# A change to a kernel

A Trainium2 kernel in Tile. Each change is traced through the code before it is run; then its result is given, and at the end why.

## The inputs

From the reference program:

~~~python
D_MODEL = 1024
BATCH = 1
SEQ = 1024
DEPTH = 1
N_MIXERS = 2
N_HGRN_LAYERS = (DEPTH + N_MIXERS - 1) // N_MIXERS
N_ATTN_LAYERS = (DEPTH - 1 + N_MIXERS - 1) // N_MIXERS
HGRN_HEAD_DIM = 128
HGRN_HEADS = D_MODEL // HGRN_HEAD_DIM
HGRN_CHUNK = 64
ATTN_HEADS = 16
ATTN_HEAD_DIM = D_MODEL // ATTN_HEADS
DILATED_GROUPS = ((128, 1), (512, 4), (2048, 16))
N_GROUPS = len(DILATED_GROUPS)
ATTN_BLOCK = 128
MLP_HIDDEN = 4 * D_MODEL
NORM_EPS = 1e-6
MIX_WIDTH = D_MODEL
CONV_WIDTH = MIX_WIDTH // 2
CONV_GROUPS = 8
CONV_K = 3
RET_WIDTH = MIX_WIDTH - CONV_WIDTH
RET_HEADS = 4
RET_HEAD_DIM = RET_WIDTH // RET_HEADS
RET_CHUNK = 128
ROPE_BASE = 10000.0
D_FF = 4 * D_MODEL
IN_COLS = 3 * CONV_WIDTH + 4 * RET_WIDTH
_drawn_inputs = setup_inputs
def setup_inputs(seed=0):
    out = dict(first_inputs(seed))
    for name, value in second_inputs(seed + 1).items():
        if name != "x":
            out[name + "_2"] = value
    return out
def setup_inputs(seed=0):
    import zlib
    import numpy as np
    out = dict(_drawn_inputs(seed))
    spreads = {}
    factors = {'hgrn_out_norm': 3.254, 'ret_norm_g_2': 3.215, 'norm_mlp': 2.721, 'conv_norm_g_2': 2.883}
    for name, (base, spread) in spreads.items():
        noise = np.random.default_rng([zlib.crc32(name.encode()), seed]).standard_normal(out[name].shape)
        drawn = base * np.exp(spread * noise) if base else spread * noise
        out[name] = __import__('jax').numpy.asarray(drawn.astype(out[name].dtype))
    for name, factor in factors.items():
        out[name] = (out[name] * factor).astype(out[name].dtype)
    return out
~~~

## The kernel

This version passes the check below. Parts that the changes do not touch are left out, as marked.

~~~python
from collections import defaultdict, deque
from contextlib import ExitStack
import numpy as np
import concourse.bacc as bacc
import concourse.bass as bass
import concourse.tile as tile
from concourse import mybir
from concourse.bass_utils import run_bass_kernel_spmd
F32 = mybir.dt.float32
F32R = mybir.dt.float32r
I32 = mybir.dt.int32
U8 = mybir.dt.uint8
AF = mybir.ActivationFunctionType
ALU = mybir.AluOpType
MUL, ADD, SUB, MAX = ALU.mult, ALU.add, ALU.subtract, ALU.max
AX = mybir.AxisListType
P = 128
T = 1024
D = 1024
KT = 8
HALF = 512
NCH = 8
EPS = 1e-6
HEAD_SCALE = float(np.float32(128.0) ** np.float32(-0.5))
N_SLOTS = 51
N_TMP = 6
N_LOOK = 2
N_SLABS = 204
LEVELS = (1, 2, 4, 8, 16, 32, 64)
C_IDENT, C_ONES = 0, 128
C_NMIX, C_NMLP, C_NFIN, C_LB, C_ONORM, C_N1, C_N2, C_FIN = (256 + 8 * i for i in range(8))
C_CW, C_CG, C_RG, C_ZETA, C_BLK = 320, 332, 336, 340, 344
C_N = 346
class Slots:
    def __init__(self, pool, n):
        self.pool = pool
        self.ready = deque(range(n))
        self.where = {}
        self.count = 0
    def get(self, name, dt=F32, shape=(P, T)):
        i = self.ready.popleft()
        self.count += 1
        t = self.pool.tile(list(shape), dt, tag=f"s{i}", name=f"{name}_{self.count}")
        self.where[id(t)] = (i, t)
        return t
    def put(self, *tiles):
        for t in tiles:
            self.ready.append(self.where.pop(id(t))[0])
class Kernel:
    def __init__(self, tc, ctx, x, w, consts, masks, tab, out):
        self.tc, self.nc = tc, tc.nc
        self.x_dram, self.w_dram, self.c_dram = x, w, consts
        self.m_dram, self.tab_dram, self.out_dram = masks, tab, out
        cp = ctx.enter_context(tc.tile_pool(name="consts", bufs=1))
        self.cp = cp
        self.sm = ctx.enter_context(tc.tile_pool(name="small", bufs=2))
        self.tp = ctx.enter_context(tc.tile_pool(name="tmp", bufs=N_TMP))
        self.slots = Slots(ctx.enter_context(tc.tile_pool(name="slots", bufs=1)), N_SLOTS)
        self.acc = ctx.enter_context(tc.tile_pool(name="acc", bufs=4, space=bass.MemoryType.PSUM))
        self.ps2 = ctx.enter_context(tc.tile_pool(name="ps2", bufs=4, space=bass.MemoryType.PSUM))
        self.slot = 0
        self.plan = defaultdict(list)
        self.n = 0
        self.stage = {}
        self.split = {}
        self.next_load = 0
        self.next_split = 0
        self.next_use = 0
        self.look = N_LOOK
    def nm(self, s):
        self.n += 1
        return f"{s}{self.n}"
    def tmp(self, shape=(P, HALF), dt=F32):
        return self.tp.tile(list(shape), dt, tag="tmp", name=self.nm("tmp"))
    def bank(self, shape=(P, HALF)):
        return self.ps2.tile(list(shape), F32, tag="ps2", name=self.nm("ps"))
    def accb(self):
        return self.acc.tile([P, HALF], F32, tag="acc", name=self.nm("acc"))
    def col(self, i, n=1):
        return self.cs[:, i:i + n]
    def at(self, delay, fn):
        self.plan[self.slot + delay].append(fn)
    def tick(self):
        for fn in self.plan.pop(self.slot, ()):
            fn()
        self.slot += 1
    def drain(self):
        while self.plan:
            self.tick()
    def load_next(self):
        i = self.next_load
        self.next_load += 1
        t = self.slots.get("w")
        self.nc.sync.dma_start(t, self.w_dram[i])
        self.stage[i] = t
    def split_next(self):
        i = self.next_split
        self.next_split += 1
        st = self.stage.pop(i)
        hi, lo = self.split_of(st)
        self.slots.put(st)
        self.split[i] = (hi, lo)
    def split_of(self, src):
        hi = self.slots.get("hi", F32R)
        lo = self.slots.get("lo", F32R)
        self.nc.scalar.copy(hi, src)
        self.nc.vector.tensor_tensor(lo, src, hi.bitcast(F32), op=SUB)
        return hi, lo
    def use(self, n=1):
        i = self.next_use
        self.next_use += n
        while self.next_split < min(i + n, N_SLABS):
            self.split_next()
        for _ in range(self.next_split, min(i + max(n, self.look + 1), N_SLABS)):
            self.at(1, self.split_next)
        while self.next_load < min(i + max(n, self.look + 1) + 2, N_SLABS):
            self.load_next()
        return [self.split.pop(j) for j in range(i, i + n)]
    def done(self, ws):
        for hi, lo in ws:
            self.slots.put(hi, lo)
    def mm3(self, ps, ah, al, bh, bl, start, stop):
        mm = self.nc.tensor.matmul
        mm(ps, lhsT=ah, rhs=bh, start=start, stop=False)
        mm(ps, lhsT=ah, rhs=bl, start=False, stop=False)
        mm(ps, lhsT=al, rhs=bh, start=False, stop=stop)
    def unit(self, w, src, half):
        hi, lo = w
        ps = self.accb()
        tk = slice(half * HALF, (half + 1) * HALF)
        for k in range(KT):
            xh, xl = src[k]
            c = slice(k * P, (k + 1) * P)
            self.mm3(ps, hi[:, c], lo[:, c], xh[:, tk], xl[:, tk], k == 0, k == KT - 1)
            if k == 3:
                self.tick()
        self.tick()
        return ps
    def unit_b(self, ws, src, pair, ps=None):
        if ps is None:
            ps = self.accb()
        for j in range(2):
            self.col_b(ws, src, 2 * pair + j, 0, KT, ps[:, j * 256:(j + 1) * 256])
            self.tick()
        return ps
    def col_b(self, ws, src, t, first, last, ps):
        for k in range(first, last):
            hi, lo = ws[k // 4]
            xh, xl = src[k]
            c = slice((k % 4) * 256, (k % 4 + 1) * 256)
            tk = slice(t * P, (t + 1) * P)
            self.mm3(ps, xh[:, tk], xl[:, tk], hi[:, c], lo[:, c], k == 0, k == KT - 1)
    def rsqrt(self, ss, n, scale, square=False, engine=None):
        ve = engine or self.nc.vector
        ms = self.sm.tile([P, n], F32, tag=f"ms{n}", name=self.nm("ms"))
        z = self.sm.tile([P, n], F32, tag=f"z{n}", name=self.nm("z"), bufs=4)
        t = self.sm.tile([P, n], F32, tag=f"t{n}", name=self.nm("t"))
        dv = self.nc.vector
        dv.tensor_scalar(ms, ss, scale, EPS, op0=MUL, op1=ADD)
        dv.tensor_scalar(z.bitcast(I32), ms.bitcast(I32), -0.5, 1597463007.0, op0=MUL, op1=ADD)
        for _ in range(3):
# ... lines 162 to 171 left out
        return z
    def square_in(self, xt, j, half, sqs, gain=1.0, engine=None):
        tk = slice(half * HALF, (half + 1) * HALF)
        if j == 0:
            self.nc.scalar.activation(sqs[:, tk], xt[:, tk], AF.Square, scale=gain)
        else:
            s = self.tmp()
            self.nc.scalar.activation(s, xt[:, tk], AF.Square, scale=gain)
            (engine or self.nc.vector).tensor_tensor(sqs[:, tk], sqs[:, tk], s, op=ADD)
    def split_x(self, xt, gain, u, half):
        tk = slice(half * HALF, (half + 1) * HALF)
        uh, ul = u
        self.nc.scalar.activation(uh[:, tk], xt[:, tk], AF.Copy, scale=gain)
        self.nc.vector.scalar_tensor_tensor(ul[:, tk], xt[:, tk], gain, uh[:, tk].bitcast(F32), op0=MUL, op1=SUB)
    def stats(self, sqs, half):
        ps = self.bank()
        for c in range(4):
            t0 = half * HALF + c * P
            self.nc.tensor.matmul(ps[:, c:c + 1], lhsT=sqs[:, t0:t0 + P], rhs=self.col(C_ONES), start=True, stop=True)
        return ps
    def spread(self, z, n):
        b = self.tmp()
        bv = b.rearrange("p (c k) -> p c k", k=P)[:, :n]
        self.nc.vector.tensor_copy(bv, z[:, :, None].to_broadcast([P, n, P]))
        return b
    def turn(self, b):
        ps = self.bank()
        for c in range(4):
            self.nc.tensor.matmul(ps[:, c * P:(c + 1) * P], lhsT=b[:, c * P:(c + 1) * P],
                                  rhs=self.ident, start=True, stop=True)
        return ps
    def norm_rows(self, sqs, half, rb, square=False, delay=2, then=None):
        ps = self.stats(sqs, half)
        z = self.rsqrt(ps[:, :4], 4, 1.0 / D, square)
        b = self.spread(z, 4)
        def fin():
            pr = self.turn(b)
            self.nc.scalar.copy(rb[:, half * HALF:(half + 1) * HALF], pr)
            if then is not None:
                then()
        self.at(delay, fin)
        return z
    def hgrn_scan(self, h, qf, kr, f, v):
        nc, S = self.nc, self.slots
        st = {}
        a = self.a_bufs[h % 2]
        a3 = a.rearrange("p (c t) -> p c t", t=P)
        def diag():
            for g in range(2):
                ps = self.bank()
                for c in range(4):
                    t = slice((4 * g + c) * P, (4 * g + c + 1) * P)
                    nc.tensor.matmul(ps[:, c * P:(c + 1) * P], lhsT=kr[:, t], rhs=qf[:, t], start=True, stop=True)
                nc.vector.copy_predicated(a[:, g * HALF:(g + 1) * HALF], self.masks[:, 7 * 512:8 * 512], ps)
            nc.vector.tensor_tensor(qf, qf, f, op=MUL)
            st["tot"] = f
            st["tots"] = S.get("tots")
            st["off"] = 0
# ... lines 230 to 254 left out
        def krt():
            st["krt"] = t = S.get("krt")
            self.transpose7(kr, t, None)
            S.put(kr)
        def states():
            st["s"] = s = S.get("s")
            self.states7(st["krt"], v, s, lambda c: st["tot"][:, c:c + 1])
            S.put(st["krt"], st["tots"])
        def outs():
            st["o"] = self.outputs(a3, v, qf, st["s"])
            S.put(v, qf, st["s"])
            st["os"] = self.head_norm(st["o"])
        def final():
            on = self.on[h] = S.get("on")
            self.turn_heads(st["os"], on, self.col(C_ONORM + h))
            S.put(st["os"])
# ... lines 271 to 276 left out
        self.at(14, final)
    def transpose7(self, src, dst, scale):
        for g in range(2):
            n = 4 - g
            ps = self.bank()
            for c in range(n):
                t = slice((4 * g + c) * P, (4 * g + c + 1) * P)
                self.nc.tensor.transpose(ps[:, c * P:(c + 1) * P], src[:, t], self.ident)
            o = dst[:, g * HALF:g * HALF + n * P]
            if scale is None:
                self.nc.scalar.copy(o, ps[:, :n * P])
            else:
                self.nc.scalar.activation(o, ps[:, :n * P], AF.Copy, scale=scale)
# ... lines 290 to 319 left out
    def head_norm(self, banks):
        nc = self.nc
        ss = self.sm.tile([P, 8], F32, tag="ss8", name=self.nm("ss"))
        for g, ps in enumerate(banks):
# ... lines 324 to 328 left out
        for g, ps in enumerate(banks):
# ... lines 330 to 333 left out
        return os_
    def turn_heads(self, os_, on, gain):
        for g in range(2):
            ps = self.bank()
            for c in range(4):
                t = slice((4 * g + c) * P, (4 * g + c + 1) * P)
                self.nc.tensor.transpose(ps[:, c * P:(c + 1) * P], os_[:, t], self.ident)
            self.nc.scalar.activation(on[:, g * HALF:(g + 1) * HALF], ps, AF.Copy, scale=gain)
    def times_rb(self, ps, half):
        z = self.tmp()
        self.nc.vector.tensor_tensor(z, ps, self.rb[:, half * HALF:(half + 1) * HALF], op=MUL)
        return z
    def gate(self, ps, half, on, yh, yl):
        nc = self.nc
        tk = slice(half * HALF, (half + 1) * HALF)
        z = self.times_rb(ps, half)
        sg = self.tmp()
        nc.scalar.activation(sg, z, AF.Sigmoid)
        nc.vector.tensor_tensor(z, z, sg, op=MUL)
        nc.vector.tensor_tensor(z, z, on[:, tk], op=MUL)
        nc.scalar.copy(yh[:, tk], z)
        nc.vector.tensor_tensor(yl[:, tk], z, yh[:, tk].bitcast(F32), op=SUB)
    def values(self, ps, pair, vs, zs):
        for j in range(2):
            self.values1(ps[:, j * 256:(j + 1) * 256], 2 * pair + j, vs, zs[pair // 2])
    def values1(self, ps, c, vs, z):
        for i in range(2):
            self.nc.scalar.activation(vs[i][:, c * P:(c + 1) * P], ps[:, i * P:(i + 1) * P],
                                      AF.Copy, scale=z[:, c % 4:c % 4 + 1])
    def run(self):
        nc, S = self.nc, self.slots
        self.cs = self.cp.tile([P, C_N], F32, name="cs")
# ... lines 366 to 368 left out
        self.next_load = 2
        def load_x(k, half):
            tk = slice(half * HALF, (half + 1) * HALF)
            nc.sync.dma_start(x[k][:, tk], self.x_dram[k, :, tk])
        def load_w(i):
            c = slice((i % 2) * HALF, (i % 2 + 1) * HALF)
            nc.sync.dma_start(wst[i // 2][:, c], self.w_dram[i // 2][:, c])
# ... lines 376 to 398 left out
        e = sm.tile([P, 8], F32, name="lb_e")
        d = sm.tile([P, 8], F32, name="lb_d")
        self.lb = sm.tile([P, 8], F32, name="lb")
        self.omlb = sm.tile([P, 8], F32, name="omlb")
        self.c1 = sm.tile([P, 8], F32, name="c1")
# ... lines 404 to 412 left out
        sqs = S.get("sqs")
        self.rb = S.get("rb")
        self.on = [None] * 8
        zs = [None, None]
        vs = [S.get("v"), S.get("v")]
        ws = [(S.get("hi", F32R), S.get("lo", F32R)) for _ in range(2)]
# ... lines 419 to 429 left out
        self.next_split = self.next_use = 2
# ... lines 431 to 452 left out
        def second_half():
            zs[1] = self.norm_rows(sqs, 1, self.rb, delay=1)
            for p in range(2):
                self.values(bp[p], 2 + p, vs, zs)
            S.put(*x, sqs, mf)
# ... lines 458 to 501 left out
        for a in u:
            S.put(*a)
        x, u, st = self.project(y, None, C_NMLP)
        self.gg = sm.tile([P, 8], F32, name="gg")
        nc.vector.tensor_tensor(self.gg, self.col(C_NFIN, 8), self.col(C_N1, 8), op=MUL)
        x, u, st = self.mlp(x, u, st, True)
        x, u, st = self.mixer2(x, u, st)
        self.mlp(x, u, st, False)
    def project(self, y, x, gain):
        nc, S = self.nc, self.slots
        if x is None:
            x = [S.get("x") for _ in range(KT)]
            for k in range(KT):
                nc.sync.dma_start(x[k], self.x_dram[k])
        u = []
        sqs = S.get("sqs")
        r2 = S.get("r2")
        for j in range(KT):
            ws = self.use()
            for half in range(2):
                tk = slice(half * HALF, (half + 1) * HALF)
                ps = self.unit(ws[0], y, half)
                if half == 0:
                    u.append((S.get("uh", F32R), S.get("ul", F32R)))
                nc.vector.tensor_tensor(x[j][:, tk], ps, x[j][:, tk], op=ADD)
                self.split_x(x[j], self.col(gain + j), u[j], half)
                self.square_in(x[j], j, half, sqs)
            self.done(ws)
        for a in y:
            S.put(*a)
        self.at(1, lambda: self.norm_rows(sqs, 0, r2, square=True))
        def second():
            self.norm_rows(sqs, 1, r2, square=True)
            S.put(sqs)
        self.at(2, second)
        return x, u, r2
    def mlp(self, x, u, r2, first):
        nc, S = self.nc, self.slots
        un, sqs = [], None
        for q in range(4):
            hid = []
            for j in range(8):
                ws = self.use()
                hid.append((S.get("hh", F32R), S.get("hl", F32R)))
                hh, hl = hid[j]
                for half in range(2):
                    tk = slice(half * HALF, (half + 1) * HALF)
                    ps = self.unit(ws[0], u, half)
                    r = self.tmp()
                    nc.scalar.activation(r, ps, AF.Relu)
                    nc.vector.scalar_tensor_tensor(r, ps, 0.0, r, op0=MAX, op1=MUL)
                    nc.scalar.copy(hh[:, tk], r)
                    nc.vector.tensor_tensor(hl[:, tk], r, hh[:, tk].bitcast(F32), op=SUB)
                self.done(ws)
            if q == 3:
                for a in u:
                    S.put(*a)
                sqs = S.get("sqs")
                if not first:
                    return self.mlp_last(x, hid, r2, sqs)
                sqg = S.get("sqg")
            for j in range(8):
                ws = self.use()
                for half in range(2):
                    ps = self.unit(ws[0], hid, half)
                    if q == 3 and half == 0:
                        un.append((S.get("uh", F32R), S.get("ul", F32R)))
                    self.add_scaled(x[j], ps, r2, half)
                    if q == 3:
                        self.split_x(x[j], self.gg[:, j:j + 1], un[j], half)
                        self.square_in(x[j], j, half, sqs)
                        self.square_in(x[j], j, half, sqg, self.col(C_NFIN + j))
                self.done(ws)
            for a in hid:
                S.put(*a)
        S.put(r2)
        return x, un, (sqs, sqg)
    def add_scaled(self, xt, ps, r2, half):
        tk = slice(half * HALF, (half + 1) * HALF)
        t = self.tmp()
        self.nc.vector.tensor_tensor(t, ps, r2[:, tk], op=MUL)
        self.nc.vector.tensor_tensor(xt[:, tk], xt[:, tk], t, op=ADD)
    def mlp_last(self, x, hid, r2, sqs):
        nc, S = self.nc, self.slots
        ws = []
        mm = nc.tensor.matmul
        for t0, n in ((0, 512), (512, 256), (768, 256)):
            tk = slice(t0, t0 + n)
            for j in range(8):
                if t0 == 0:
                    ws.append(self.use()[0])
                hi, lo = ws[j]
                ps = self.accb()[:, :n]
                for k in range(KT):
                    xh, xl = hid[k]
                    c = slice(k * P, (k + 1) * P)
                    self.mm3(ps, hi[:, c], lo[:, c], xh[:, tk], xl[:, tk], k == 0, k == KT - 1)
                    if k == 3:
                        self.tick()
                self.tick()
                t = self.tmp((P, n))
                nc.vector.tensor_tensor(t, ps, r2[:, tk], op=MUL)
                nc.vector.tensor_tensor(x[j][:, tk], x[j][:, tk], t, op=ADD)
                if j == 0:
                    nc.scalar.activation(sqs[:, tk], x[j][:, tk], AF.Square)
                else:
                    sq = self.tmp((P, n))
                    nc.scalar.activation(sq, x[j][:, tk], AF.Square)
                    if j < 7:
                        nc.vector.tensor_tensor(sqs[:, tk], sqs[:, tk], sq, op=ADD)
            st = {}
            m = n // P
            def stat(t0=t0, m=m, sq=sq, st=st):
                ps = self.bank()
                for c in range(m):
                    o = ps[:, c:c + 1]
                    mm(o, lhsT=sqs[:, t0 + c * P:t0 + (c + 1) * P], rhs=self.col(C_ONES), start=True, stop=False)
                    mm(o, lhsT=sq[:, c * P:(c + 1) * P], rhs=self.col(C_ONES), start=False, stop=True)
                st["b"] = self.spread(self.rsqrt(ps[:, :m], m, 1.0 / D), m)
            def store(tk=tk, n=n, m=m, st=st):
                ps = self.bank()
                for c in range(m):
                    mm(ps[:, c * P:(c + 1) * P], lhsT=st["b"][:, c * P:(c + 1) * P], rhs=self.ident,
                       start=True, stop=True)
                for j in range(8):
                    o = self.tmp((P, n))
                    nc.vector.scalar_tensor_tensor(o, x[j][:, tk], self.col(C_FIN + j), ps[:, :n], op0=MUL, op1=MUL)
                    nc.sync.dma_start(self.out_dram[j, :, tk], o)
            self.at(1, stat)
            self.at(3, store)
        self.drain()
    def mixer2(self, x, u, sqs):
        nc, S = self.nc, self.slots
        self.rb = rb = S.get("rb")
        rx = S.get("rx")
        cos, sin, dx = S.get("cos"), S.get("sin"), S.get("dx")
# ... lines 638 to 641 left out
        on = self.on = [None] * 4
        def rotate(half):
            tk = slice(half * HALF, (half + 1) * HALF)
            for t in (cos, sin):
                nc.vector.tensor_tensor(t[:, tk], t[:, tk], rb[:, tk], op=MUL)
        def st(half):
# ... lines 648 to 650 left out
            m = self.sm.tile([P, 4], F32, tag="m4", name=self.nm("m"))
# ... lines 652 to 658 left out
            def fin():
                nc.scalar.copy(rb[:, tk], self.turn(b))
                nc.scalar.copy(rx[:, tk], self.turn(b1))
                rotate(half)
                if half == 1:
                    S.put(*sqs)
                    for j in range(KT):
                        self.at(2 + j, lambda j=j: normed(j))
            self.at(2, fin)
        def normed(j):
            nc.vector.scalar_tensor_tensor(x[j], x[j], self.col(C_NFIN + j), rx, op0=MUL, op1=MUL)
            if j == KT - 1:
                S.put(rx)
# ... lines 672 to 727 left out
        for j in range(4):
# ... lines 729 to 734 left out
            self.done(ws)
            S.put(on[j])
        self.drain()
        S.put(rb, dx)
        for a in u:
            S.put(*a)
        return self.project(y, x, C_N2)
    def conv_norm(self, i, yc, half, y):
        nc, S = self.nc, self.slots
        tk = slice(half * HALF, (half + 1) * HALF)
        sq = self.tmp()
        nc.scalar.activation(sq, yc[:, tk], AF.Square)
        st = {}
        def stat():
            ps = self.bank()
            for c in range(4):
                nc.tensor.matmul(ps[:, 2 * c:2 * c + 2], lhsT=sq[:, c * P:(c + 1) * P], rhs=self.col(C_BLK, 2),
                                 start=True, stop=True)
            z = self.rsqrt(ps[:, :8], 8, 1.0 / 64)
            b = st["b"] = self.tmp()
            nc.vector.tensor_copy(b.rearrange("p (c k) -> p c k", k=64), z[:, :, None].to_broadcast([P, 8, 64]))
        def fin():
            ps = self.turn(st["b"])
            if half == 0:
                y[i] = (S.get("yh", F32R), S.get("yl", F32R))
            yh, yl = y[i]
            nc.vector.scalar_tensor_tensor(yc[:, tk], ps, self.col(C_CG + i), yc[:, tk], op0=MUL, op1=MUL)
            nc.scalar.copy(yh[:, tk], yc[:, tk])
            nc.vector.tensor_tensor(yl[:, tk], yc[:, tk], yh[:, tk].bitcast(F32), op=SUB)
            if half == 1:
                S.put(yc)
        self.at(1, stat)
        self.at(3, fin)
    def retention(self, h, q, k, v, dx):
        nc, S = self.nc, self.slots
        st = {}
# ... lines 771 to 786 left out
        def kt():
            st["kt"] = t = S.get("kt")
            self.transpose7(k, t, self.col(C_ZETA + h))
            S.put(k)
        def states():
            s = st["s"] = S.get("s")
            self.states7(st["kt"], v, s, lambda c: cd)
            S.put(st["kt"])
        def outs():
            o = self.outputs(st["a"].rearrange("p (c t) -> p c t", t=P), v, q, st["s"])
            S.put(v, q, st["s"], st["a"])
            st["os"] = self.head_norm(o)
        def final():
            on = self.on[h] = S.get("on")
            self.turn_heads(st["os"], on, self.col(C_RG + h))
            S.put(st["os"])
# ... lines 803 to 807 left out
def shape_tables():
# ... lines 809 to 815 left out
    half = 64
# ... lines 817 to 833 left out
    return masks.reshape(P, 448), tab, zeta, blk
def slabs(w):
    return w.reshape(8, P, -1, P).transpose(2, 1, 0, 3).reshape(-1, P, 1024)
def slabs2(w):
    return w.reshape(2, 4, P, -1, 256).transpose(3, 0, 2, 1, 4).reshape(-1, P, 1024)
def kernel(**inputs):
# ... lines 840 to 842 left out
    sq, sf, sg = slabs(wi[:, :1024]), slabs(wi[:, 1024:2048]), slabs(wi[:, 3072:])
# ... lines 844 to 847 left out
    w += list(sg) + list(slabs(a["hgrn_w_out"][0]))
    def mlp(w1, w2):
        s1, r = slabs(w1), []
        for q in range(4):
            r += list(s1[8 * q:8 * q + 8]) + list(slabs(w2[1024 * q:1024 * (q + 1)]))
        return r
    w += mlp(a["mlp_w1"][0], a["mlp_w2"][0])
    z = a["w_in_2"]
    cb, cc, ch = (slabs(z[:, 512 * i:512 * (i + 1)]) for i in range(3))
    rq, rk, rg = (slabs(z[:, 1536 + 512 * i:1536 + 512 * (i + 1)]) for i in (0, 1, 3))
# ... lines 858 to 862 left out
    w += list(rg) + list(slabs(a["w_out_2"]))
    w += mlp(a["w_up_2"], a["w_down_2"])
    w = np.stack(w)
    assert w.shape[0] == N_SLABS
# ... lines 867 to 869 left out
        np.eye(P, dtype=f32), np.ones((P, P), f32),
# ... lines 871 to 874 left out
    xt = np.ascontiguousarray(a["x"][0].T).reshape(KT, P, T)
    nc = bacc.Bacc("TRN2", target_bir_lowering=False, num_devices=1, dynamic_dma_scratch_size=1024)
    arrays, args = {}, []
    for name, v in (("x", xt), ("w", w), ("consts", consts), ("masks", masks), ("tab", tab)):
        v = np.ascontiguousarray(v)
        arrays[f"in_{name}"] = v
        args.append(nc.dram_tensor(f"in_{name}", v.shape, mybir.dt.from_np(v.dtype), kind="ExternalInput").ap())
    args.append(nc.dram_tensor("out_y", (KT, P, T), F32, kind="ExternalOutput").ap())
# ... lines 883 to 890 left out
~~~

## The check

Each version is built for the chip and then run in the instruction-level simulator with its race detector on. The run must end, and the outputs must be finite and agree with the reference within bounds. A version can fail by a data race, a semaphore race, a deadlock, NaN or inf, wrong values, a read of memory that it has not written, or a refusal by the build. The simulator fills memory that was never written with NaN and refuses most reads of bytes that still belong to an earlier tile. Tile gives a tile its slot at its first write; tiles of one tag take their slots in the order in which the code first writes them, while other ready work may be reordered; a deadlock over slots is found when the kernel is built. The race detector takes semaphore waits and drains, with what follows from them, as order. Queue order serves between TensorE's matmuls and transposes, except in the row-tile case below; on another engine it does not order a compute instruction's write after an earlier compute instruction's read, whatever the distance. It also counts as data races, when nothing orders them, two engines on one PSUM bank and 32-partition quadrant, reads included; two matmuls from different row tiles of one tiling mode into one bank and quadrant; and two Pool instructions in which different Q7 cores both read or both write the same 16 partitions, the cores being counted from each operand's start partition. A wait on an engine's compute instruction covers its earlier compute instructions. Most reads of SBUF or PSUM bytes last written under another tensor's name are refused, padding included.

## Change 1, to the kernel above

~~~diff
--- before.py
+++ after.py
@@ -22,10 +22,12 @@
 NCH = 8
 EPS = 1e-6
 HEAD_SCALE = float(np.float32(128.0) ** np.float32(-0.5))
-N_SLOTS = 51
-N_TMP = 6
+N_SLOTS = 50
+N_TMP = 8
 N_LOOK = 2
 N_SLABS = 204
+FIRST_MLP, SECOND_MLP = 40, 140
+MLP_SLABS = 64
 LEVELS = (1, 2, 4, 8, 16, 32, 64)
 C_IDENT, C_ONES = 0, 128
 C_NMIX, C_NMLP, C_NFIN, C_LB, C_ONORM, C_N1, C_N2, C_FIN = (256 + 8 * i for i in range(8))
@@ -38,10 +40,13 @@
         self.where = {}
         self.count = 0
     def get(self, name, dt=F32, shape=(P, T)):
+        if not self.ready:
+            from collections import Counter
+            raise RuntimeError(f"{name} {Counter(n for _, _, n in self.where.values())}")
         i = self.ready.popleft()
         self.count += 1
         t = self.pool.tile(list(shape), dt, tag=f"s{i}", name=f"{name}_{self.count}")
-        self.where[id(t)] = (i, t)
+        self.where[id(t)] = (i, t, name)
         return t
     def put(self, *tiles):
         for t in tiles:
@@ -67,6 +72,8 @@
         self.next_split = 0
         self.next_use = 0
         self.look = N_LOOK
+        self.limit = FIRST_MLP
+        self.dram = ctx.enter_context(tc.tile_pool(name="dram", bufs=1, space=bass.MemoryType.DRAM))
     def nm(self, s):
         self.n += 1
         return f"{s}{self.n}"
@@ -81,8 +88,9 @@
     def at(self, delay, fn):
         self.plan[self.slot + delay].append(fn)
     def tick(self):
-        for fn in self.plan.pop(self.slot, ()):
-            fn()
+        while self.slot in self.plan:
+            for fn in self.plan.pop(self.slot):
+                fn()
         self.slot += 1
     def drain(self):
         while self.plan:
@@ -93,6 +101,9 @@
         t = self.slots.get("w")
         self.nc.sync.dma_start(t, self.w_dram[i])
         self.stage[i] = t
+    def load_to(self, n):
+        while self.next_load < n:
+            self.load_next()
     def split_next(self):
         i = self.next_split
         self.next_split += 1
@@ -109,11 +120,11 @@
     def use(self, n=1):
         i = self.next_use
         self.next_use += n
-        while self.next_split < min(i + n, N_SLABS):
+        while self.next_split < min(i + n, self.limit):
             self.split_next()
-        for _ in range(self.next_split, min(i + max(n, self.look + 1), N_SLABS)):
+        for _ in range(self.next_split, min(i + max(n, self.look + 1), self.limit)):
             self.at(1, self.split_next)
-        while self.next_load < min(i + max(n, self.look + 1) + 2, N_SLABS):
+        while self.next_load < min(i + max(n, self.look + 1) + 2, self.limit + 2):
             self.load_next()
         return [self.split.pop(j) for j in range(i, i + n)]
     def done(self, ws):
@@ -501,113 +512,373 @@
         S.put(self.masks, *self.a_bufs, self.rb)
         for a in u:
             S.put(*a)
-        x, u, st = self.project(y, None, C_NMLP)
+        sp, us, rb = self.project(y, None, C_NMLP, True)
         self.gg = sm.tile([P, 8], F32, name="gg")
         nc.vector.tensor_tensor(self.gg, self.col(C_NFIN, 8), self.col(C_N1, 8), op=MUL)
-        x, u, st = self.mlp(x, u, st, True)
-        x, u, st = self.mixer2(x, u, st)
-        self.mlp(x, u, st, False)
-    def project(self, y, x, gain):
+        x, u, st = self.mlp(sp, us, rb, True)
+        sp, us, rb = self.mixer2(x, u, st)
+        self.mlp(sp, us, rb, False)
+    PARTS = {"P1": ("A11", "B11"), "P2": ("A12", "B21"), "P3": ("S4", "B22"), "P4": ("A22", "T4"),
+             "P5": ("S1", "T1"), "P6": ("S2", "T2"), "P7": ("S3", "T3")}
+    def hilo(self, dst_hi, dst_lo, src, engine=None):
+        self.nc.scalar.copy(dst_hi, src)
+        (engine or self.nc.vector).tensor_tensor(dst_lo, src, dst_hi.bitcast(F32), op=SUB)
+    def expand(self, st, names, engines, full_lo=None):
+        S = self.slots
+        H = HALF
+        b0, b1 = slice(0, H), slice(H, 2 * H)
+        e = engines
+        def blocks(key, pair, tiles):
+            for n, c in zip(pair, (b0, b1)):
+                st[n] = (tiles[0][:, c], tiles[1][:, c])
+            st[key] = tiles
+        def two(key, src, pair, engine=None):
+            t = (S.get("hi", F32R), S.get("lo", F32R))
+            self.hilo(t[0], t[1], src, engine)
+            blocks(key, pair, t)
+        def one(key, src, name):
+            t = S.get("hl", F32R)
+            self.hilo(t[:, b0], t[:, b1], src)
+            st[name] = (t[:, b0], t[:, b1])
+            st[key] = (t,)
+        if names == "A":
+            def full():
+                two("k_full", st["1"], ("A11", "A12"), full_lo)
+            def sums_f():
+                f = st["f"] = S.get("f")
+                e[0].tensor_tensor(f[:, b0], st["2"][:, b0], st["2"][:, b1], op=ADD)
+                e[1].tensor_tensor(f[:, b1], f[:, b0], st["1"][:, b0], op=SUB)
+            def sums_g():
+                g = st["g"] = S.get("g")
+                e[2].tensor_tensor(g[:, b0], st["1"][:, b0], st["2"][:, b0], op=SUB)
+                e[3].tensor_tensor(g[:, b1], st["1"][:, b1], st["f"][:, b1], op=SUB)
+            def split_f():
+                two("k_f", st["f"], ("S1", "S2"))
+                S.put(st["f"])
+            def split_g():
+                two("k_g", st["g"], ("S3", "S4"))
+                S.put(st["g"])
+            def single():
+                one("k_one", st["2"][:, b1], "A22")
+        else:
+            def full():
+                two("k_full", st["2"], ("B21", "B22"), full_lo)
+            def sums_f():
+                f = st["f"] = S.get("f")
+                e[0].tensor_tensor(f[:, b0], st["1"][:, b1], st["1"][:, b0], op=SUB)
+                e[1].tensor_tensor(f[:, b1], st["2"][:, b1], f[:, b0], op=SUB)
+            def sums_g():
+                g = st["g"] = S.get("g")
+                e[2].tensor_tensor(g[:, b0], st["2"][:, b1], st["1"][:, b1], op=SUB)
+                e[3].tensor_tensor(g[:, b1], st["2"][:, b0], st["f"][:, b1], op=SUB)
+            def split_f():
+                two("k_f", st["f"], ("T1", "T2"))
+                S.put(st["f"])
+            def split_g():
+                two("k_g", st["g"], ("T3", "T4"))
+                S.put(st["g"])
+            def single():
+                one("k_one", st["1"][:, b0], "B11")
+        def drop():
+            S.put(st["1"], st["2"])
+        return dict(full=full, sums_f=sums_f, sums_g=sums_g, split_f=split_f, split_g=split_g,
+                    single=single, drop=drop)
+    STEPS = ("full", "sums_f", "sums_g", "single", "split_f", "split_g")
+    def expand_at(self, s, offsets, before=None):
+        def single():
+            s["single"]()
+            s["drop"]()
+        for n, o in zip(self.STEPS, offsets):
+            f = single if n == "single" else s[n]
+            if n == "full" and before is not None:
+                f = lambda g=f: (before(), g())
+            self.at(o, f)
+    def prep_w(self, i, offsets, full_lo=None):
+        st = {}
+        p = self.nc.gpsimd
+        def before():
+            st["1"], st["2"] = self.stage.pop(i), self.stage.pop(i + 1)
+        self.expand_at(self.expand(st, "A", (p, p, p, p), full_lo), offsets, before)
+        return st
+    ORDER = ("P1", "P2", "P3", "P5", "P6", "P7", "P4")
+    W_FREE = {"P2": ("k_full",), "P6": ("k_f",), "P7": ("k_g",), "P4": ("k_one",)}
+    B_FREE = {"P1": ("k_one",), "P3": ("k_full",), "P6": ("k_f",), "P4": ("k_g",)}
+    def group(self, w, bs, c0, out, free):
+        for n, name in enumerate(self.ORDER):
+            an, bn = self.PARTS[name]
+            ps = self.accb() if n % 2 == 0 else self.bank()
+            ah, al = w[an]
+            for k, b in enumerate(bs):
+                c = slice(c0 + k * P, c0 + (k + 1) * P)
+                bh, bl = b[bn]
+                self.mm3(ps, ah[:, c], al[:, c], bh, bl, k == 0, k == len(bs) - 1)
+            for sets, table in free:
+                for key in table.get(name, ()):
+                    for st in sets:
+                        self.slots.put(*st[key])
+            self.tick()
+            out(name, ps)
+    def project(self, y, x, gain, first):
         nc, S = self.nc, self.slots
-        if x is None:
-            x = [S.get("x") for _ in range(KT)]
-            for k in range(KT):
-                nc.sync.dma_start(x[k], self.x_dram[k])
-        u = []
+        xs = [None] * KT
         sqs = S.get("sqs")
-        r2 = S.get("r2")
-        for j in range(KT):
-            ws = self.use()
-            for half in range(2):
-                tk = slice(half * HALF, (half + 1) * HALF)
-                ps = self.unit(ws[0], y, half)
-                if half == 0:
-                    u.append((S.get("uh", F32R), S.get("ul", F32R)))
-                nc.vector.tensor_tensor(x[j][:, tk], ps, x[j][:, tk], op=ADD)
-                self.split_x(x[j], self.col(gain + j), u[j], half)
-                self.square_in(x[j], j, half, sqs)
-            self.done(ws)
-        for a in y:
-            S.put(*a)
-        self.at(1, lambda: self.norm_rows(sqs, 0, r2, square=True))
-        def second():
-            self.norm_rows(sqs, 1, r2, square=True)
-            S.put(sqs)
-        self.at(2, second)
-        return x, u, r2
-    def mlp(self, x, u, r2, first):
-        nc, S = self.nc, self.slots
-        un, sqs = [], None
-        for q in range(4):
-            hid = []
-            for j in range(8):
+        sp = [self.dram.tile([P, T], F32, name=self.nm("xs"), tag=f"xs{j}") for j in range(KT)]
+        us = [{} for _ in range(4)]
+        n = 0
+        v, p = nc.vector, nc.gpsimd
+        base = (SECOND_MLP, FIRST_MLP)[first]
+        self.look = 1
+        for kp in range(4):
+            for j in (kp, kp + 4):
+                if x is None:
+                    xs[j] = S.get("x")
+                    nc.sync.dma_start(xs[j], self.x_dram[j])
+                else:
+                    xs[j] = x[j]
                 ws = self.use()
-                hid.append((S.get("hh", F32R), S.get("hl", F32R)))
-                hh, hl = hid[j]
+                if j == 7:
+                    self.w0 = self.prep_w(base, (0, 4, 4, 4, 5, 5))
                 for half in range(2):
                     tk = slice(half * HALF, (half + 1) * HALF)
-                    ps = self.unit(ws[0], u, half)
-                    r = self.tmp()
-                    nc.scalar.activation(r, ps, AF.Relu)
-                    nc.vector.scalar_tensor_tensor(r, ps, 0.0, r, op0=MAX, op1=MUL)
-                    nc.scalar.copy(hh[:, tk], r)
-                    nc.vector.tensor_tensor(hl[:, tk], r, hh[:, tk].bitcast(F32), op=SUB)
+                    ps = self.unit(ws[0], y, half)
+                    if j == 7 and half == 1:
+                        for a in y:
+                            S.put(*a)
+                    nc.vector.tensor_tensor(xs[j][:, tk], ps, xs[j][:, tk], op=ADD)
+                    self.square_in(xs[j], n, half, sqs)
                 self.done(ws)
-            if q == 3:
-                for a in u:
-                    S.put(*a)
-                sqs = S.get("sqs")
-                if not first:
-                    return self.mlp_last(x, hid, r2, sqs)
-                sqg = S.get("sqg")
-            for j in range(8):
-                ws = self.use()
+                n += 1
+            self.blocks_of_u(kp, xs, sp, gain, us[kp])
+        rb = S.get("rb")
+        def stats():
+            self.norm_rows(sqs, 0, rb)
+            self.norm_rows(sqs, 1, rb)
+            S.put(sqs)
+        self.at(1, stats)
+        return sp, us, rb
+    def blocks_of_u(self, kp, xs, sp, gain, st):
+        nc, S = self.nc, self.slots
+        v, p = nc.vector, nc.gpsimd
+        s = self.expand(st, "B", (p, p, p, p) if kp < 3 else (p, v, p, v))
+        def scaled():
+            for n, j in (("1", kp), ("2", kp + 4)):
+                st[n] = S.get("us")
+                nc.scalar.activation(st[n], xs[j], AF.Copy, scale=self.col(gain + j))
+                nc.scalar.dma_start(sp[j], xs[j])
+                S.put(xs[j])
+        if kp < 3:
+            self.expand_at(s, (0, 0, 1, 1, 2, 2), scaled)
+        else:
+            scaled()
+            for n in ("sums_f", "single", "full", "sums_g", "split_f", "split_g", "drop"):
+                s[n]()
+    def mlp(self, sp, us, rb, first):
+        nc, S = self.nc, self.slots
+        v, p = nc.vector, nc.gpsimd
+        base = (SECOND_MLP, FIRST_MLP)[first]
+        hid = [self.dram.tile([P, T], F32, name=self.nm("hid"), tag=f"hid{j}") for j in range(32)]
+        eighth = {}
+        x = [None] * KT
+        w_next = self.w0
+        def load_hid(e, kp):
+            st = eighth.setdefault(e, [{}, {}])[kp]
+            for n, j in (("1", 4 * e + kp), ("2", 4 * e + 2 + kp)):
+                st[n] = S.get("h")
+                nc.sync.dma_start(st[n], hid[j])
+        def blocks_of_hid(e, kp, offsets):
+            self.expand_at(self.expand(eighth[e][kp], "B", (p, p, p, p), p if kp == 0 else None), offsets)
+        def load_x(g):
+            for j in (g, g + 4):
+                x[j] = S.get("x")
+                nc.sync.dma_start(x[j], sp[j])
+        def hidden(i):
+            st = {}
+            def emit(r, h, ps, other):
+                tk = slice(h * HALF, (h + 1) * HALF)
+                t = self.tmp()
+                v.tensor_tensor(t, ps, other, op=ADD)
+                v.scalar_tensor_tensor(t, t, 0.0, rb[:, tk], op0=MAX, op1=MUL)
+                nc.scalar.activation(t, t, AF.Square)
+                nc.scalar.dma_start(hid[2 * i + r][:, tk], t)
+            def out(name, ps):
+                if name == "P1":
+                    st["p1"] = self.tmp()
+                    nc.scalar.copy(st["p1"], ps)
+                elif name == "P2":
+                    emit(0, 0, ps, st["p1"])
+                elif name in ("P3", "P5"):
+                    st[name] = ps
+                elif name == "P6":
+                    u2 = st["u2"] = self.tmp()
+                    v.tensor_tensor(u2, ps, st["p1"], op=ADD)
+                    t = self.tmp()
+                    v.tensor_tensor(t, st["P5"], u2, op=ADD)
+                    emit(0, 1, st["P3"], t)
+                elif name == "P7":
+                    u3 = st["u3"] = self.tmp()
+                    v.tensor_tensor(u3, ps, st["u2"], op=ADD)
+                    emit(1, 1, st["P5"], u3)
+                else:
+                    emit(1, 0, ps, st["u3"])
+            return out
+        for i in range(16):
+            w = w_next
+            free = [([w], self.W_FREE)]
+            w_next = self.prep_w(base + 2 * i + 2, (1, 1, 2, 3, 4, 5))
+            self.at(0, lambda n=base + 2 * i + 4: self.load_to(n))
+            if i == 15:
+                free.append((us, self.B_FREE))
+                load_hid(0, 0)
+                load_hid(0, 1)
+                blocks_of_hid(0, 0, (2, 0, 1, 1, 4, 6))
+                blocks_of_hid(0, 1, (3, 1, 2, 2, 4, 6))
+                self.at(5, lambda: [load_x(g) for g in range(4)])
+            self.group(w, us, 0, hidden(i), free)
+        S.put(rb)
+        accs = []
+        def sums(e, g):
+            if e == 0:
+                accs.append((S.get("acc"), S.get("acc")))
+            a, b = accs[g]
+            A, B = slice(0, HALF), slice(HALF, T)
+            own = {"P1": a[:, A], "P6": a[:, B], "P7": b[:, A], "P5": b[:, B]}
+            res = {"P2": x[g][:, A], "P3": x[g][:, B], "P4": x[g + 4][:, A]}
+            def out(name, ps):
+                if name in own and e == 0:
+                    nc.scalar.copy(own[name], ps)
+                else:
+                    t = own.get(name, res.get(name))
+                    v.tensor_tensor(t, ps, t, op=ADD)
+            return out
+        base2 = base + 32
+        tail = dict(hs=[None] * 4, ws=[None] * 4)
+        def tail_w(i):
+            st = self.stage.pop(base2 + 28 + i)
+            tail["ws"][i] = self.split_of(st)
+            S.put(st)
+        def tail_load(k):
+            tail[k] = S.get("h")
+            nc.sync.dma_start(tail[k], hid[28 + k])
+        def tail_h(k):
+            tail["hs"][k] = self.split_of(tail[k])
+            S.put(tail.pop(k))
+        for d in range(14):
+            e = d // 2
+            w = w_next
+            if d < 13:
+                w_next = self.prep_w(base2 + 2 * d + 2, (8, 8, 9, 10, 11, 12), p)
+                self.at(3, lambda n=base2 + 2 * d + 4: self.load_to(n))
+            if d % 2 == 0 and e < 6:
+                self.at(12, lambda e=e: load_hid(e + 1, 0))
+                self.at(16, lambda e=e: load_hid(e + 1, 1))
+                self.at(14, lambda e=e: blocks_of_hid(e + 1, 0, (3, 1, 2, 3, 9, 12)))
+                self.at(17, lambda e=e: blocks_of_hid(e + 1, 1, (6, 3, 4, 5, 8, 10)))
+            if d == 12:
+                for k in range(4):
+                    self.at(6 + 4 * k, lambda k=k: tail_load(k))
+                    self.at(9 + 4 * k, lambda k=k: tail_h(k))
+            if d == 13:
+                self.at(0, lambda: self.load_to(base2 + 30))
+                self.at(6, lambda: tail_w(0))
+                self.at(7, lambda: tail_w(1))
+                self.at(8, lambda: self.load_to(base2 + 32))
+                self.at(12, lambda: tail_w(2))
+                self.at(14, lambda: tail_w(3))
+            for q in range(2):
+                g = 2 * (d % 2) + q
+                free = []
+                if q == 1:
+                    free.append(([w], self.W_FREE))
+                if g == 3:
+                    free.append((eighth[e], self.B_FREE))
+                self.group(w, eighth[e], q * 256, sums(e, g), free)
+        combine = lambda g: self.combine(x, accs, g)
+        if first:
+            return self.mlp_first_end(x, combine, tail, base2 + 32)
+        self.mlp_last(x, combine, tail)
+    def combine(self, x, accs, g):
+        S = self.slots
+        v, p = self.nc.vector, self.nc.gpsimd
+        a, b = accs[g]
+        A, B = slice(0, HALF), slice(HALF, T)
+        p1, u2, u3, p5 = a[:, A], a[:, B], b[:, A], b[:, B]
+        x1, x2 = x[g], x[g + 4]
+        def first():
+            p.tensor_tensor(x1[:, A], x1[:, A], p1, op=ADD)
+            v.tensor_tensor(u2, u2, p1, op=ADD)
+            v.tensor_tensor(u3, u3, u2, op=ADD)
+            v.tensor_tensor(x2[:, A], x2[:, A], u3, op=ADD)
+        def second():
+            v.tensor_tensor(u2, u2, p5, op=ADD)
+            p.tensor_tensor(x1[:, B], x1[:, B], u2, op=ADD)
+            v.tensor_tensor(u3, u3, p5, op=ADD)
+            v.tensor_tensor(x2[:, B], x2[:, B], u3, op=ADD)
+            S.put(a, b)
+        return first, second
+    def tail_unit(self, tail, j, tk, n):
+        g = j % 4
+        hi, lo = tail["ws"][2 * (g // 2) + j // 4]
+        ps = self.accb()[:, :n]
+        for k in range(4):
+            xh, xl = tail["hs"][k]
+            c0 = (k // 2) * HALF + (g % 2) * 256 + (k % 2) * P
+            c = slice(c0, c0 + P)
+            self.mm3(ps, hi[:, c], lo[:, c], xh[:, tk], xl[:, tk], k == 0, k == 3)
+        self.tick()
+        return ps
+    def mlp_first_end(self, x, combine, tail, nxt):
+        nc, S = self.nc, self.slots
+        sqs, sqg = S.get("sqs"), S.get("sqg")
+        un = [None] * KT
+        self.limit = SECOND_MLP
+        self.look = N_LOOK
+        self.next_split = self.next_use = nxt
+        n = 0
+        for g in range(4):
+            first, second = combine(g)
+            first()
+            second()
+            if g == 2:
+                self.at(0, lambda: self.load_to(nxt + 2))
+            if g == 3:
+                self.at(0, self.split_next)
+                self.at(2, self.split_next)
+                self.at(3, lambda: self.load_to(nxt + 3))
+            for j in (g, g + 4):
                 for half in range(2):
-                    ps = self.unit(ws[0], hid, half)
-                    if q == 3 and half == 0:
-                        un.append((S.get("uh", F32R), S.get("ul", F32R)))
-                    self.add_scaled(x[j], ps, r2, half)
-                    if q == 3:
-                        self.split_x(x[j], self.gg[:, j:j + 1], un[j], half)
-                        self.square_in(x[j], j, half, sqs)
-                        self.square_in(x[j], j, half, sqg, self.col(C_NFIN + j))
-                self.done(ws)
-            for a in hid:
-                S.put(*a)
-        S.put(r2)
+                    tk = slice(half * HALF, (half + 1) * HALF)
+                    ps = self.tail_unit(tail, j, tk, HALF)
+                    if half == 0:
+                        un[j] = (S.get("uh", F32R), S.get("ul", F32R))
+                    nc.vector.tensor_tensor(x[j][:, tk], x[j][:, tk], ps, op=ADD)
+                    self.split_x(x[j], self.gg[:, j:j + 1], un[j], half)
+                    self.square_in(x[j], n, half, sqs, engine=nc.gpsimd)
+                    self.square_in(x[j], n, half, sqg, self.col(C_NFIN + j))
+                n += 1
+            if g % 2:
+                self.done(tail["ws"][g - 1:g + 1])
+        self.done(tail["hs"])
         return x, un, (sqs, sqg)
-    def add_scaled(self, xt, ps, r2, half):
-        tk = slice(half * HALF, (half + 1) * HALF)
-        t = self.tmp()
-        self.nc.vector.tensor_tensor(t, ps, r2[:, tk], op=MUL)
-        self.nc.vector.tensor_tensor(xt[:, tk], xt[:, tk], t, op=ADD)
-    def mlp_last(self, x, hid, r2, sqs):
+    def mlp_last(self, x, combine, tail):
         nc, S = self.nc, self.slots
-        ws = []
         mm = nc.tensor.matmul
+        sqs = S.get("sqs")
+        steps = [combine(g) for g in range(4)]
         for t0, n in ((0, 512), (512, 256), (768, 256)):
             tk = slice(t0, t0 + n)
-            for j in range(8):
-                if t0 == 0:
-                    ws.append(self.use()[0])
-                hi, lo = ws[j]
-                ps = self.accb()[:, :n]
-                for k in range(KT):
-                    xh, xl = hid[k]
-                    c = slice(k * P, (k + 1) * P)
-                    self.mm3(ps, hi[:, c], lo[:, c], xh[:, tk], xl[:, tk], k == 0, k == KT - 1)
-                    if k == 3:
-                        self.tick()
-                self.tick()
-                t = self.tmp((P, n))
-                nc.vector.tensor_tensor(t, ps, r2[:, tk], op=MUL)
-                nc.vector.tensor_tensor(x[j][:, tk], x[j][:, tk], t, op=ADD)
-                if j == 0:
+            for i, j in enumerate((0, 4, 1, 5, 2, 6, 3, 7)):
+                if t0 == 0 and i % 2 == 0:
+                    steps[j][0]()
+                ps = self.tail_unit(tail, j, tk, n)
+                if t0 == 0 and i % 2 == 1:
+                    steps[j - 4][1]()
+                nc.vector.tensor_tensor(x[j][:, tk], x[j][:, tk], ps, op=ADD)
+                if i == 0:
                     nc.scalar.activation(sqs[:, tk], x[j][:, tk], AF.Square)
                 else:
                     sq = self.tmp((P, n))
                     nc.scalar.activation(sq, x[j][:, tk], AF.Square)
-                    if j < 7:
+                    if i < 7:
                         nc.vector.tensor_tensor(sqs[:, tk], sqs[:, tk], sq, op=ADD)
             st = {}
             m = n // P
@@ -627,8 +898,8 @@
                     o = self.tmp((P, n))
                     nc.vector.scalar_tensor_tensor(o, x[j][:, tk], self.col(C_FIN + j), ps[:, :n], op0=MUL, op1=MUL)
                     nc.sync.dma_start(self.out_dram[j, :, tk], o)
-            self.at(1, stat)
-            self.at(3, store)
+            self.at(2, stat)
+            self.at(5, store)
         self.drain()
     def mixer2(self, x, u, sqs):
         nc, S = self.nc, self.slots
@@ -735,10 +1006,10 @@
             self.done(ws)
             S.put(on[j])
         self.drain()
-        S.put(rb, dx)
+        S.put(rb)
         for a in u:
             S.put(*a)
-        return self.project(y, x, C_N2)
+        return self.project(y, x, C_N2, False)
     def conv_norm(self, i, yc, half, y):
         nc, S = self.nc, self.slots
         tk = slice(half * HALF, (half + 1) * HALF)
@@ -784,6 +1055,8 @@
             xi = dx[:, 512 + h * P:512 + (h + 1) * P]
             nc.vector.tensor_tensor(q.rearrange("p (c t) -> p c t", t=P), q.rearrange("p (c t) -> p c t", t=P),
                                     xi[:, None, :].to_broadcast([P, NCH, P]), op=MUL)
+            if h == 3:
+                S.put(dx)
         def kt():
             st["kt"] = t = S.get("kt")
             self.transpose7(k, t, self.col(C_ZETA + h))
@@ -845,12 +1118,11 @@
     w = []
     for p in range(4):
         w += [sv[2 * p], sv[2 * p + 1], sf[2 * p], sq[2 * p], sf[2 * p + 1], sq[2 * p + 1]]
-    w += list(sg) + list(slabs(a["hgrn_w_out"][0]))
+    pairs = [0, 4, 1, 5, 2, 6, 3, 7]
+    w += list(sg) + [slabs(a["hgrn_w_out"][0])[j] for j in pairs]
     def mlp(w1, w2):
-        s1, r = slabs(w1), []
-        for q in range(4):
-            r += list(s1[8 * q:8 * q + 8]) + list(slabs(w2[1024 * q:1024 * (q + 1)]))
-        return r
+        w2 = w2.reshape(8, 2, 2, P, 2, 2, 2, P)
+        return list(slabs(w1)) + list(w2.transpose(0, 5, 4, 3, 1, 6, 2, 7).reshape(32, P, 1024))
     w += mlp(a["mlp_w1"][0], a["mlp_w2"][0])
     z = a["w_in_2"]
     cb, cc, ch = (slabs(z[:, 512 * i:512 * (i + 1)]) for i in range(3))
@@ -860,7 +1132,7 @@
         w += [rq[h], rk[h]]
     for i in range(4):
         w += [cc[i], ch[i], cb[i]]
-    w += list(rg) + list(slabs(a["w_out_2"]))
+    w += list(rg) + [slabs(a["w_out_2"])[j] for j in pairs]
     w += mlp(a["w_up_2"], a["w_down_2"])
     w = np.stack(w)
     assert w.shape[0] == N_SLABS
~~~

### Trace

1. The diff, in order.
 - Constants: N_SLOTS 51 to 50, N_TMP 6 to 8, and slab bases 40 and 140.
 - `Slots.get` raises when it is empty and stores a third field, the name.
 - `__init__` gains a limit and a DRAM pool.
 - `tick` loops while its slot has entries, so `at(0, ...)` from inside a tick runs in that tick. `load_to` is added, and `use` is bounded by `limit`.
 - `run` passes `sp, us, rb` in place of `x, u, st`.
 - `expand`, `prep_w` and `group` form seven products from half blocks.
 - `project` writes x to DRAM tiles, builds block sets and schedules `rb` through `stats`.
 - `mlp` is rewritten around `hidden`, `sums`, `combine` and a tail.
 - `mlp_last` takes its statistics at delays 2 and 5.
 - `mixer2` and `retention` free `dx` earlier. The host reorders slabs.

2. Do the seven products give the right sums? For A, `f[:, b0]` = A21+A22 = S1, `f[:, b1]` = S1−A11 = S2, `g[:, b0]` = A11−A21 = S3 and `g[:, b1]` = A12−S2 = S4. For B, T1 = B12−B11, T2 = B22−T1, T3 = B22−B12 and T4 = B21−T2. Then C11 = P1+P2, C12 = P1+P6+P5+P3, C21 = P1+P6+P7+P4 and C22 = P1+P6+P7+P5. `hidden` forms u2 = P6+p1 and u3 = P7+u2, and emits p1+P2, P3+(P5+u2), P4+u3 and P5+u3. All four match. `combine` forms the same sums in place; `u3` takes `u2` before `p5` is added. The algebra holds.

3. Does the w2 slab layout agree? The shape (8,2,2,P,2,2,2,P) is e, K half, kp, row, a, b, q, m. The transpose (0,5,4,3,1,6,2,7) gives slab e·4+2b+a and column Khalf·512+q·256+kp·128+m. `prep_w(base2 + 2*d)` with d = 2e+b takes a = 0 and 1, and `c0 = q * 256`. `load_hid` takes tiles 4e+kp and 4e+2+kp. The tail uses `2 * (g // 2) + j // 4` and `(k // 2) * HALF + (g % 2) * 256 + (k % 2) * P`. All agree.

4. Are block sets freed too early? W_FREE releases k_full after P2 (A11 is used in P1, A12 in P2), k_f after P6, k_g after P7 (S4 is used in P3) and k_one after P4. B_FREE releases k_one after P1, k_full after P3, k_f after P6 and k_g after P4. Each release follows the last use in `ORDER`.

5. Are the PSUM tiles held legally? Each group takes four `acc` tiles (P1, P3, P6, P4) and three `ps2` tiles (P2, P5, P7). P3 is held until P6 and P5 until P7, each pool having four buffers. GpSimd operands in `combine`, `expand` and `square_in(..., engine=nc.gpsimd)` are slot or tmp tiles in SBUF. The Trainium skill's PSUM page bars GpSimd from PSUM, and none of these touches it.

6. Who writes `rb` before its first read? `project` ends with `rb = S.get("rb")` and `self.at(1, stats)`. Let s be the slot number then; every unit has already ticked. `at` places `stats` in `plan[s+1]`. Nothing ticks afterwards in `project`, in the two `gg` lines of `run`, or in `mlp` before `group`: `prep_w` and `self.at(0, ...)` only schedule.

7. Trip i = 0 of `group`, by hand.
 - P1: matmuls; tick runs slot s; `out("P1")` copies to p1.
 - P2: matmuls; tick runs slot s+1, so `stats` runs. `norm_rows(sqs, 0, rb)` has `delay=2`, and `self.at(delay, fin)` goes to `plan[s+3]`, since `self.slot` is still s+1. Only `fin` writes `rb`, by `self.nc.scalar.copy(rb[:, half * HALF:(half + 1) * HALF], pr)`.
 - Still P2: `out("P2")` calls `emit(0, 0, ps, st["p1"])`, which issues `v.scalar_tensor_tensor(t, t, 0.0, rb[:, tk], op0=MAX, op1=MUL)` with tk = 0:512.
 - P3: tick runs s+2; out only stores ps.
 - P5: tick runs s+3, and both `fin` calls write `rb`.
 - P6: `emit(0, 1, ...)` reads `rb[:, 512:1024]`, now written.

8. Does the new `while self.slot in self.plan` pull `fin` forward? It repeats only for entries at the current slot, and `fin` sits two slots later. It does not.

9. Could the scheduler still place the write first? The read of `rb[:, 0:512]` in P2 is traced before any write of that tile. Dependencies come from access history, so this read has no writer to wait for and the later copy is a write after it. Tile gives the slot at the first write, so at this read the tile owns no bytes. The slot's bytes are then an earlier tile's or never written. The old code read `r2` first in `add_scaled`, after seventeen units with two ticks each, so the same delays sufficed there; here the first read comes at the second tick.

10. Does the second call repeat it? `mixer2` returns `self.project(y, x, C_N2, False)`, and `mlp` follows with no tick between, so the same read recurs there.

11. The remaining places, briefly. `mlp_last` holds `sq` until the third tick of the next pass, and the one tmp taken in between fits eight buffers. Its A halves get `steps[j][0]` before the first add, and its B halves get `[1]` before the pass at 512. The slot total over `mixer2`, `retention` and `hgrn_scan` cannot be formed, since their lines are partly left out. DRAM tiles `xs` and `hid` are written before the `load_x` and `load_hid` calls that read them, through tracked tiles.

12. The fault in step 7 is certain on every schedule: the first hidden output multiplies by `rb[:, 0:512]` two slots before the copy that first writes it. The forecast is a read of memory that the tile has not written. A refusal at build for the slotless read is the nearest alternative; wrong values or NaN would only be consequences of the same read.

Verdict before the run: it reads memory that it has not written, or goes out of bounds (chance of passing: 4 in 100).

### Result

The version deadlocked.

~~~text
DeadlockException: Deadlock detected!
Tile hi_549_7835 (needed by I-7837, InstTensorCopy from kernel.py::524) is waiting for a slot of tag 's35' of pool 'slots' (bufs=1); all of that tag's slots are held by h_531_7738.
Tile w_563_7928 (needed by I-7929, InstDMACopy from kernel.py::102) is waiting for a slot of tag 's14' of pool 'slots' (bufs=1); all of that tag's slots are held by f_544_7814.
If the tiles on a line above must be live at the same time, raise bufs= for their tag or give some of them another tag.
  line 1155, in kernel: with tile.TileContext(nc) as tc, ExitStack() as ctx:
~~~

## Trying a fix

The first line names `hi_549`, written in `hilo`, waiting on s35 under `h_531`. In eighth 1's second set, offsets `(6, 3, 4, 5, 8, 10)` run `single` and its drop at 5 but `full` at 6. Counting gets, `h_531` is that set's `st["2"]`, `f_544` the next weights' f. Two slots are free at the drop; 546, 547 and 548 precede `hi_549`, which takes `h_531`'s slot and copies from `h_531`: it waits for itself. `w_563` on s14 is likely a consequence. The change's offsets set this off. `full` must precede the drop; moving `single` to 6 lets P3 free first. Both eighth 0 tuples have the same slip. Step 7's `rb` read also needs mending: half 0's `fin` goes to delay 0, inside P2's tick.

~~~diff
--- before.py
+++ after.py
@@ -652,5 +652,5 @@
         rb = S.get("rb")
         def stats():
-            self.norm_rows(sqs, 0, rb)
+            self.norm_rows(sqs, 0, rb, delay=0)
             self.norm_rows(sqs, 1, rb)
             S.put(sqs)
@@ -731,6 +731,6 @@
                 load_hid(0, 0)
                 load_hid(0, 1)
-                blocks_of_hid(0, 0, (2, 0, 1, 1, 4, 6))
-                blocks_of_hid(0, 1, (3, 1, 2, 2, 4, 6))
+                blocks_of_hid(0, 0, (2, 0, 1, 2, 4, 6))
+                blocks_of_hid(0, 1, (3, 1, 2, 3, 4, 6))
                 self.at(5, lambda: [load_x(g) for g in range(4)])
             self.group(w, us, 0, hidden(i), free)
@@ -773,5 +773,5 @@
                 self.at(16, lambda e=e: load_hid(e + 1, 1))
                 self.at(14, lambda e=e: blocks_of_hid(e + 1, 0, (3, 1, 2, 3, 9, 12)))
-                self.at(17, lambda e=e: blocks_of_hid(e + 1, 1, (6, 3, 4, 5, 8, 10)))
+                self.at(17, lambda e=e: blocks_of_hid(e + 1, 1, (6, 3, 4, 6, 8, 10)))
             if d == 12:
                 for k in range(4):
~~~

`full` now precedes `single` and the drop in every printed tuple, so no block copy reads a returned tile. The moved `single` holds two h slots one tick longer; after P3 frees four, 48 of 50 are held at most there. The `rb` copy for half 0 runs before P2's `emit`; half 1's runs at P5, before P6. It adds a `ps2` bank while P2's is held, but the statistics banks free independently. The remaining risks are the bounds of the seven-product sums and faults in left-out lines. Chance of passing: 70 in 100.

The patched version passed the check.

The run confirms that the patched version builds and agrees with the reference in the simulator; it was not run on a chip. It does not test the tuples and `delay=0` separately, so the `rb` hunk is not proven alone. The patch cures the slot fault. It gives up one tick of earlier release for every pair of h tiles under the three changed tuples, which is eight pairs in each `mlp` call. `expand_at` still drops inside `single`, so a later tuple could repeat the slip; that is another place to mend.

## Why change 1 failed

`expand_at` lets `single()` call `s["drop"]()`, which puts both source tiles back in `Slots.ready`. That is safe, whatever is handed out next, only if every other reader of them is traced first. A tile handed out later from that deque has the tag of the returned one, and by `bufs=1` its first write waits for the old tile's release, hence for all its readers. When that first write is itself one of those readers, no order exists.

Before the change, `split_next` kept this rule by its shape: `split_of(st)` took `hi` and `lo` and traced both reads, and only then came `self.slots.put(st)`.

On a chip. The build stops while the instructions are being ordered, so no program exists and nothing reaches a chip.

The trace in hindsight. Step 4 asked "Are block sets freed too early?" but tested only W_FREE and B_FREE. No step visited `s["drop"]()` or compared the `full` and `single` offsets. It was assumed that source tiles outlive their readers. Setting `STEPS` beside the tuples shows which put `single` before `full`, while `(3, 1, 2, 3, 9, 12)` is safe, since `full` is queued first. A count of the gets after the drop then suggests the reuse.

Step 11 set the slots aside because a total "cannot be formed"; the release order needed no total.

Steps 6 to 9 named a second fault, the read of `rb` at P2 of i = 0. Their tick count holds, but the message does not report it, so step 12's forecast of it as the failure was wrong. The patched version lacks that read: with `delay=0`, the first half's copy into `rb` is traced in P2's own tick, ahead of `emit`. No run had the tuples mended and this read left in, so its outcome alone is not known.

To carry over. When a manual slot allocator frees a source inside one of several separately scheduled steps, compare the offset of the freeing step with that of every other reader at each call. A reader traced after the release can be given its own source's slot as its output.
